# A change to a kernel

A Trainium2 kernel in Tile. Each change is traced through the code before it is run; then its result is given, and at the end why.

## The inputs

From the reference program:

~~~python
D_MODEL = 1024
BATCH = 1
SEQ = 256
DEPTH = 2
DIFF_QK_DIM = 64
DIFF_V_DIM = 2 * DIFF_QK_DIM
N_DIFF_HEADS = (D_MODEL // 2) // DIFF_V_DIM
DIFF_WIDTH = N_DIFF_HEADS * DIFF_V_DIM
SG_GROUP_DIM = 128
N_SG_GROUPS = (D_MODEL // 2) // SG_GROUP_DIM
SG_WIDTH = N_SG_GROUPS * SG_GROUP_DIM
MIX_WIDTH = DIFF_WIDTH + SG_WIDTH
CHUNK = 128
QK_COLS = N_DIFF_HEADS * 2 * DIFF_QK_DIM
IN_COLS = 2 * QK_COLS + DIFF_WIDTH + 2 * SG_WIDTH
ROPE_THETA = 10000.0
Q_BLOCK = 128
N_EXPERT_GROUPS = 4
EXPERTS_PER_GROUP = 8
N_EXPERTS = N_EXPERT_GROUPS * EXPERTS_PER_GROUP
TOP_K_IN_GROUP = 2
D_EXPERT = 512
DEEPNORM_ALPHA = (2.0 * DEPTH) ** 0.25
DEEPNORM_BETA = (8.0 * DEPTH) ** -0.25
LN_EPS = 1e-5
ADA_SCALE = 0.1
kernel_name = "hymba_diffattn_sgmlp_hmoe_deepnorm"
~~~

The reference program's inputs, by name, type and shape:

~~~text
x: float32 [1, 256, 1024]
c: float32 [1, 1024]
w_ada: float32 [2, 1024, 6144]
b_ada: float32 [2, 6144]
w_in: float32 [2, 1024, 2560]
lambda_q1: float32 [2, 64]
lambda_k1: float32 [2, 64]
lambda_q2: float32 [2, 64]
lambda_k2: float32 [2, 64]
subln_g: float32 [2, 128]
sg_ln_g: float32 [2, 4, 128]
sg_ln_b: float32 [2, 4, 128]
w_spatial: float32 [2, 4, 128, 128]
b_spatial: float32 [2, 4, 128]
w_out: float32 [2, 1024, 1024]
ln1_g: float32 [2, 1024]
ln1_b: float32 [2, 1024]
w_group: float32 [2, 1024, 4]
b_group: float32 [2, 4]
w_router: float32 [2, 4, 1024, 8]
b_router: float32 [2, 4, 8]
w_gate: float32 [2, 32, 1024, 512]
w_up: float32 [2, 32, 1024, 512]
w_down: float32 [2, 32, 512, 1024]
ln2_g: float32 [2, 1024]
ln2_b: float32 [2, 1024]
~~~

## The kernel

This version passes the check below. Parts that the changes do not touch are left out, as marked.

~~~python
import math
from contextlib import ExitStack
import concourse.bass as bass
import concourse.tile as tile
from concourse import mybir
from concourse._compat import with_exitstack
F32 = mybir.dt.float32
BF16 = mybir.dt.bfloat16
I32 = mybir.dt.int32
AF = mybir.ActivationFunctionType
ALU = mybir.AluOpType
AX = mybir.AxisListType
PSUM = bass.MemoryType.PSUM
P = 128
SLOTS = 64
RING = 16
UNCOND = 4
EPS = 1e-5
LNEXP = "natural_log_exp_and_others"
OFF = 1024.0
@with_exitstack
def kernel_body(
# ... lines 23 to 28 left out
):
    nc = tc.nc
    V, S, G, T = nc.vector, nc.scalar, nc.gpsimd, nc.tensor
    L = w_in.shape[0]
    D = x.shape[2]
    NT = x.shape[1]
    NTC = NT // P
    KD = D // P
    DE = w_gate.shape[3]
    KF = DE // P
    NE = w_gate.shape[1]
    NG = w_group.shape[2]
    EG = NE // NG
    NQ = NE // 4
    H = 4
    ALPHA = (2.0 * L) ** 0.25
    HALF = D // 2
    ctx.enter_context(tc.manual_schedule())
    ring = ctx.enter_context(tc.tile_pool(name="ring", bufs=1))
    const = ctx.enter_context(tc.tile_pool(name="const", bufs=1))
    small = ctx.enter_context(tc.tile_pool(name="small", bufs=2))
    rows = ctx.enter_context(tc.tile_pool(name="rows", bufs=2))
    pa = ctx.enter_context(tc.tile_pool(name="pa", bufs=2, space=PSUM))
    py = ctx.enter_context(tc.tile_pool(name="py", bufs=4, space=PSUM))
    pm = ctx.enter_context(tc.tile_pool(name="pm", bufs=2, space=PSUM))
    stream = []
    def add(key, src):
        stream.append((key, src))
    def add_k(keys_srcs):
        for hf in range(2):
            for key, w in keys_srcs:
                add(key + (hf,), w.rearrange("(p k) f -> p k f", k=KD)[:, 4 * hf:4 * hf + 4, :])
    def add_ada(l, qs):
        add_k([(("ada", l, q), w_ada[l][:, q * 512:(q + 1) * 512]) for q in qs])
    def add_in(l, secs):
        for s in secs:
            add_k([(("in", l, s), w_in[l][:, s * 512:(s + 1) * 512])])
    def add_out(l):
        for hf in (1, 0):
            for h in range(2):
                add(("out", l, h, hf), w_out[l][hf * 512:(hf + 1) * 512, h * 512:(h + 1) * 512]
                    .rearrange("(k p) f -> p k f", p=P))
    def add_experts(l):
        for e in range(0, NE, 2):
            for nm, w in (("gate", w_gate), ("up", w_up)):
                add_k([((nm, l, e + j), w[l, e + j]) for j in (0, 1)])
            for h in range(2):
                for j in (0, 1):
                    add(("down", l, e + j, h), w_down[l, e + j][:, h * 512:(h + 1) * 512]
                        .rearrange("(k p) f -> p k f", p=P))
    Q_, K_, V_, U_, VS_ = 0, 1, 2, 3, 4
# ... lines 80 to 95 left out
    slots = [ring.tile([P, 4 * 512], F32, tag=f"w{i}", name=f"w{i}") for i in range(RING)]
# ... lines 97 to 113 left out
    def done(*keys):
        done_keys.update(keys)
        while pos["done"] < len(stream) and stream[pos["done"]][0] in done_keys:
            held.pop(stream[pos["done"]][0])
            pos["done"] += 1
        pump()
    cT = const.tile([P, KD], F32, name="cT")
    nc.sync.dma_start(cT, c.rearrange("o (p k) -> (o p) k", k=KD))
    X = const.tile([P, NTC, KD, P], F32, name="X")
    hT = const.tile([P, KD, NT], F32, name="hT")
    def Xn(tci, half=None):
        v = X[:, tci] if half is None else X[:, tci, :, half * 64:(half + 1) * 64]
        return v.rearrange("t k p -> t p k")
    badac = const.tile([P, L, 6, KD], F32, name="badac")
    nc.sync.dma_start(badac, b_ada.rearrange("l (s p k) -> p l s k", s=6, k=KD))
    cos = const.tile([P, NTC, 32], F32, name="cos")
    nc.sync.dma_start(cos, rope_cos.rearrange("(c p) f -> p c f", p=P))
    sin = const.tile([P, NTC, 32], F32, name="sin")
    nc.sync.dma_start(sin, rope_sin.rearrange("(c p) f -> p c f", p=P))
    pump(6)
    for tci in range(NTC):
        nc.sync.dma_start(hT.rearrange("p k t -> p (k t)")[:, tci * D:(tci + 1) * D], x[0, tci * P:(tci + 1) * P, :])
    pump()
    ident = const.tile([P, P], F32, name="ident")
    G.memset(ident, 0.0)
    G.affine_select(ident, ident, pattern=[[-1, P]], base=0, channel_multiplier=1,
                    compare_op=ALU.not_equal, fill=1.0)
    identb = const.tile([P, P], BF16, name="identb")
    V.tensor_copy(identb, ident)
    maskb = const.tile([P, P], BF16, name="maskb")
    G.memset(maskb, 0.0)
    G.affine_select(maskb, maskb, pattern=[[-1, P]], base=0, channel_multiplier=1,
                    compare_op=ALU.is_ge, fill=-3.0e37)
    onesb = const.tile([P, P], BF16, name="onesb")
    G.memset(onesb, 1.0)
    upper = const.tile([P, P], BF16, name="upper")
    G.memset(upper, 1.0)
    G.affine_select(upper, upper, pattern=[[1, P]], base=0, channel_multiplier=-1,
                    compare_op=ALU.is_gt, fill=0.0)
    ones = const.tile([1, P], F32, name="ones")
    G.memset(ones, 1.0)
    iota = const.tile([P, SLOTS], F32, name="iota")
    G.iota(iota, pattern=[[1, SLOTS]], base=-int(OFF), channel_multiplier=0,
           allow_small_or_imprecise_dtypes=True)
    desc = const.tile([P, 8], F32, name="desc")
    G.iota(desc, pattern=[[-1, 8]], base=8, channel_multiplier=0, allow_small_or_imprecise_dtypes=True)
    onec = const.tile([P, 1], F32, name="onec")
    G.memset(onec, 1.0)
    dma = G.dma_start
    lncol = const.tile([P, 4, L, KD], F32, name="lncol")
    assert L == 2
    R_LN1G, R_LN1B, R_LN2G, R_LN2B, R_ADA, R_SG, R_BS, R_RT, NROW = 0, 2, 4, 6, 8, 12, 14, 15, 16
    rw3 = const.tile([P, D], BF16, name="rw3")
    pick3 = const.tile([P, 32], BF16, name="pick3")
    pick = const.tile([P, 32], F32, name="pick")
    V.tensor_tensor(pick, ident[:, 0:32], ident[:, 64:96], op=ALU.add)
    V.tensor_tensor(pick3, pick, ident[:, 96:128], op=ALU.add)
    four = const.tile([NROW, 4, 32], F32, name="four")
    V.tensor_copy(four, ident[0:NROW, 0:32].unsqueeze(1).to_broadcast([NROW, 4, 32]))
    rws = const.tile([NROW, 1], F32, name="rws")
    G.memset(rws, ALPHA)
    for r in (R_LN2G + L - 1, R_LN2B + L - 1):
        G.affine_select(rws, rws, pattern=[[0, 1]], base=-r, channel_multiplier=1,
                        compare_op=ALU.not_equal, fill=1.0)
    G.affine_select(rws, rws, pattern=[[0, 1]], base=R_ADA - 1, channel_multiplier=-1,
                    compare_op=ALU.is_ge, fill=1.0)
    sublnc = const.tile([P, L], F32, name="sublnc")
    selg = const.tile([P, 2], F32, name="selg")
    for i in range(2):
        V.tensor_tensor(selg[:, i:i + 1], ident[:, 64 * i:64 * i + 1], ident[:, 64 * i + 32:64 * i + 33], op=ALU.add)
    wrs = [const.tile([P, KD, NG + NE], F32, name=f"wr{l}") for l in range(L)]
    wTs = [const.tile([P, 4, P], F32, name=f"wT{l}") for l in range(L)]
    lam = const.tile([P, L], F32, name="lam")
    stage = {}
    def lam_init(l):
        return 0.8 - 0.6 * math.exp(-0.3 * l)
    def setup_loads(fp):
        rw = fp.tile([NROW, D], F32, tag="zu", name="rw")
# ... lines 192 to 205 left out
        lst = fp.tile([1, 4, L * 64], F32, tag="aT", name="lamst")
# ... lines 207 to 209 left out
        for l in range(L):
            wsp = fp.tile([P, 4, P], F32, tag="e", name=f"wsp{l}")
# ... lines 212 to 217 left out
        for l in range(L):
            st = fp.tile([P, 3 * P], F32, tag="aT", name=f"rst{l}")
# ... lines 220 to 225 left out
    def setup_compute():
        for l in range(L):
            wsp = stage.pop(("w", l))
            ps = pm.tile([P, 4, P], F32, tag="m", name=f"wTps{l}")
# ... lines 230 to 234 left out
        sm = const.tile([1, 2, L], F32, name="lamsm")
        V.tensor_reduce(sm, lst[:, 0::2, :].rearrange("o v (l f) -> o v l f", l=L), axis=AX.X, op=ALU.add)
        ex = const.tile([1, 2, L], F32, name="lamex")
        S.activation(ex, sm, AF.Exp)
        lr = const.tile([1, L], F32, name="lamrow")
# ... lines 240 to 242 left out
        ps = pm.tile([P, 512], F32, tag="m", name="lamps")
        T.matmul(ps[:, 0:L], ones, lr, start=True, stop=True)
        V.tensor_copy(lam, ps[:, 0:L])
    def split_rows(fp):
        rw = stage.pop("rw")
        V.tensor_scalar_mul(rw, rw, rws)
        for c0 in (0, 512):
            cs = slice(c0, c0 + 512)
            ps = pm.tile([P, 512], F32, tag="m", name="rwps")
# ... lines 252 to 254 left out
            r1 = fp.tile([P, 512], F32, tag="t2", name="rwr")
# ... lines 256 to 258 left out
            V.tensor_copy(rw3[96:P, cs], r1[96:P])
    def spread(ps, r, c0, n, start, stop):
        T.matmul(ps, pick3[:, r:r + 1].to_broadcast([P, ps.shape[0]]), rw3[:, c0:c0 + n], start=start, stop=stop)
    csl = const.tile([P, KD], F32, name="csl")
    S.activation(csl, cT, AF.Silu)
    csw = const.tile([P, KD, 32], F32, name="csw")
    V.tensor_copy(csw, csl.unsqueeze(2).to_broadcast([P, KD, 32]))
    S.preload_act_table_set(LNEXP)
    modc = const.tile([P, L, 4, KD], F32, name="modc")
    def ada_add(l, first, raw):
        src = 0 if first == 0 else 3
        V.tensor_tensor(modc[:, l, first:first + 2, :], raw, badac[:, l, src:src + 2, :], op=ALU.add)
    def ada_cols(l, first, base, pool):
        ps = pa.tile([P, 512], F32, tag="a", name=f"ada{l}_{base}")
# ... lines 273 to 278 left out
        r = pool.tile([P, 512], F32, tag="t2", name=f"adar{l}_{first}")
        S.copy(r, ps)
        raw = small.tile([P, 2, KD], F32, tag="adaraw", name=f"adaraw{l}_{first}")
        for k0 in (0, 4):
            tp = pm.tile([64, 4, 2, 2, 32], F32, tag="m", name="adaT")
# ... lines 284 to 289 left out
    def ada_cols_first(l, first, base, pool, x_in):
        raw = small.tile([P, 2, KD], F32, tag="adaraw", name=f"adaraw{l}_{first}")
        for q in range(4):
            ps = pa.tile([P, 512], F32, tag="a", name=f"ada{l}_{base}_{q}")
            for hf in range(2):
                w = held["ada", l, base + q, hf]
                for j in range(4):
                    T.matmul(ps[32 * j:32 * j + 32], csw[:, 4 * hf + j, :], w[:, j, :],
                             start=(hf == 0), stop=(hf == 1))
                done(("ada", l, base + q, hf))
            r = pool.tile([P, 512], F32, tag="t2", name=f"adar{l}_{first}_{q}")
            S.copy(r, ps)
            h = q % 2
            if q == 2:
                x_in()
            for k0 in (0, 4):
                tp = pm.tile([64, 4, 4, 32], F32, tag="m", name="adaT")
                for k in range(4):
                    T.transpose(tp[:, k].rearrange("p j c -> p (j c)"), r[:, k0 + k::KD], ident)
                V.tensor_reduce(raw[64 * h:64 * h + 64, q // 2, k0:k0 + 4], tp[:, :, :, 0], axis=AX.X, op=ALU.add)
        ada_add(l, first, raw)
    def gate_sum(l, base, which):
        ps = pa.tile([P, 512], F32, tag="a", name=f"gate{l}_{base}")
        for i in range(2):
            spread(ps[64 * i:64 * i + 32], R_ADA + 2 * l + which // 3, i * 512, 512, True, False)
        for k in range(0, KD, 2):
            for i in range(2):
                w = held["ada", l, base + i, k // 4]
                for j in range(2):
                    p0 = 64 * i + 32 * j
                    T.matmul(ps[p0:p0 + 32], csw[:, k + j, :], w[:, (k + j) % 4, :],
                             start=(k == 0 and j == 1), stop=(k == KD - 2))
            if k % 4 == 2:
                done(*[("ada", l, base + i, k // 4) for i in range(2)])
        return ps
    def gate_copy(l, which, ps, pool):
        r = pool.tile([P, 512], F32, tag="t2", name=f"gr{l}_{which}")
        S.copy(r, ps)
        return r
    def gate_finish(l, which, ps, pool, r=None):
        if r is None:
            r = gate_copy(l, which, ps, pool)
        full = rows.tile([P, D], F32, tag="row", name=f"gt{l}_{which}")
        for h in range(2):
            ps2 = pm.tile([P, 512], F32, tag="m", name="gtps")
            T.matmul(ps2, selg[:, h:h + 1].to_broadcast([P, P]), r, start=True, stop=True)
            S.activation(full[:, h * 512:(h + 1) * 512], ps2, AF.Identity, bias=onec)
        return full
    def rescale_step(h, r, op):
        ps = pm.tile([P, 512], F32, tag="m", name="rsps")
        spread(ps, r, h * 512, 512, True, True)
        for tci in range(NTC):
            V.tensor_tensor(Xn(tci, h), Xn(tci, h), ps.rearrange("t (p k) -> t p k", k=KD), op=op)
    def rescale(rg, rb):
        for h in range(2):
            rescale_step(h, rg, ALU.mult)
            rescale_step(h, rb, ALU.add)
    def affine_cols(l, sub):
        gc = small.tile([P, KD], F32, tag=f"gc{sub}", name=f"gc{l}_{sub}")
        bc = small.tile([P, KD], F32, tag=f"bc{sub}", name=f"bc{l}_{sub}")
        sh, sc = modc[:, l, 2 * sub, :], modc[:, l, 2 * sub + 1, :]
        V.tensor_scalar_add(gc, sc, 1.0)
        if sub == 0 and l == 0:
            V.tensor_copy(bc, sh)
            return gc, bc
        g, b = (lncol[:, 0, l], lncol[:, 1, l]) if sub else (lncol[:, 2, l - 1], lncol[:, 3, l - 1])
        V.tensor_tensor(bc, b, gc, op=ALU.mult)
        V.tensor_tensor(bc, bc, sh, op=ALU.add)
        V.tensor_tensor(gc, gc, g, op=ALU.mult)
        return gc, bc
    def rstd_of(dst, v, scale, shape, nm):
        ve = small.tile(shape, F32, tag="rs_v" + nm, name="rsv")
        V.tensor_scalar(ve, v, scale, EPS, op0=ALU.mult, op1=ALU.add)
        y = small.tile(shape, F32, tag="rs_y" + nm, name="rsy")
        S.activation(y, ve, AF.Ln)
        S.activation(y, y, AF.Exp, scale=-0.5)
        t = small.tile(shape, F32, tag="rs_t" + nm, name="rst")
        if shape[1] == 1:
            V.scalar_tensor_tensor(t, y, ve, y, op0=ALU.mult, op1=ALU.mult)
        else:
            V.tensor_tensor(t, y, y, op=ALU.mult)
            V.tensor_tensor(t, t, ve, op=ALU.mult)
        V.tensor_scalar(t, t, -0.5, 1.5, op0=ALU.mult, op1=ALU.add)
        V.tensor_tensor(dst, y, t, op=ALU.mult)
    def mean_rstd(st):
        mv = small.tile([P, 2], F32, tag="mv", name="mv")
        V.bn_aggr(mv, st)
        rs = small.tile([P, 1], F32, tag="rs", name="rs")
        rstd_of(rs, mv[:, 1:2], 1.0, [P, 1], "ln")
        return mv[:, 0:1], rs
    def normalise(tci):
        st = small.tile([P, 2, 6], F32, tag="bnst", name="bnst")
        flat = X[:, tci].rearrange("t k p -> t (k p)")
        for h in range(2):
            V.bn_stats(st[:, h, :], flat[:, h * 512:(h + 1) * 512])
        mu, rs = mean_rstd(st)
        V.tensor_scalar(flat, flat, mu, rs, op0=ALU.subtract, op1=ALU.mult)
    def normalise_psum(tci, ps):
        st = small.tile([P, 2, 6], F32, tag="bnst", name="bnst")
        for h in range(2):
            V.bn_stats(st[:, h, :], ps[h])
        mu, rs = mean_rstd(st)
        nm = small.tile([P, 1], F32, tag="nm", name="nm")
        V.scalar_tensor_tensor(nm, mu, -1.0, rs, op0=ALU.mult, op1=ALU.mult)
        S.activation(Xn(tci, 1), ps[1].rearrange("t (p k) -> t p k", k=KD), AF.Identity, scale=rs, bias=nm)
        V.tensor_scalar(Xn(tci, 0), ps[0].rearrange("t (p k) -> t p k", k=KD), mu, rs,
                        op0=ALU.subtract, op1=ALU.mult)
    def make_hT(gc, bc, tci):
        for kk in range(0, KD, 4):
            ps = pm.tile([P, 4, P], F32, tag="m", name="hTps")
            for k in range(4):
                T.transpose(ps[:, k, :], X[:, tci, kk + k, :], ident)
            for i in range(4):
                k = kk + i
                dst = hT[:, k, tci * P:(tci + 1) * P]
                if kk == 0:
                    V.tensor_scalar(dst, ps[:, i, :], gc[:, k:k + 1], bc[:, k:k + 1], op0=ALU.mult, op1=ALU.add)
                else:
                    S.activation(dst, ps[:, i, :], AF.Identity, scale=gc[:, k:k + 1], bias=bc[:, k:k + 1])
    def section(l, s, tci):
        ps = pa.tile([P, 512], F32, tag="a", name=f"sec{l}_{s}_{tci}")
        for k in range(KD):
            T.matmul(ps, hT[:, k, tci * P:(tci + 1) * P], held["in", l, s, k // 4][:, k % 4, :],
                     start=(k == 0), stop=(k == KD - 1))
            if tci == NTC - 1 and k % 4 == 3:
                done(("in", l, s, k // 4))
        return ps
    def mixing(l, fp, y_prev):
        gc, bc = affine_cols(l, 0)
        if l > 0:
            gsum1 = gate_sum(l, 4, 2)
            normalise_psum(0, y_prev[0])
        for tci in range(NTC):
            make_hT(gc, bc, tci)
            if tci == 0:
                if l > 0:
                    normalise_psum(1, y_prev[1])
# ... lines 427 to 432 left out
        qk = fp.tile([P, 2, H, NT], F32, tag="qk", name="qk")
        wT = wTs[l]
        rq = {}
        def rope(ps, which, tci):
            pv = ps.rearrange("t (m h f) -> t m h f", h=2, f=32)
            a = fp.tile([P, 8, 2, 32], F32, tag="t2", name="ropea")
            b = fp.tile([P, 8, 2, 32], F32, tag="t2", name="ropeb")
# ... lines 440 to 448 left out
        def qk_T(which, tci):
            a = rq.pop((which, tci))
            ps = pm.tile([P, H, P], F32, tag="m", name="qkTps")
            for h in range(H):
                T.transpose(ps[:, h, :], a[:, h * P:(h + 1) * P], ident)
            S.copy(qk[:, which, :, tci * P:(tci + 1) * P], ps)
        zv = fp.tile([P, NTC, 512], F32, tag="zv", name="zv")
        def vs_part(tci):
            ps = section(l, VS_, tci)
            S.activation(zv[:, tci, :], ps, AF.Gelu)
        def vs_norm():
            mv = small.tile([P, NTC, 4, 2], F32, tag="sgmv", name="sgmv")
            for tci in range(NTC):
                for g in range(4):
                    st = small.tile([P, 6], F32, tag="sgst", name="sgst")
                    V.bn_stats(st, zv[:, tci, g * P:(g + 1) * P])
                    V.bn_aggr(mv[:, tci, g, :], st)
            rs = small.tile([P, NTC, 4], F32, tag="sgrs", name="sgrs")
            rstd_of(rs.rearrange("p c g -> p (c g)"), mv[:, :, :, 1].rearrange("p c g -> p (c g)"), 1.0,
                    [P, NTC * 4], "sg")
            for tci in range(NTC):
                for g in range(4):
                    z = zv[:, tci, g * P:(g + 1) * P]
                    V.tensor_scalar(z, z, mv[:, tci, g, 0:1], rs[:, tci, g:g + 1], op0=ALU.subtract, op1=ALU.mult)
            for c0, op in ((0, ALU.mult), (512, ALU.add)):
                ps = pm.tile([P, 512], F32, tag="m", name="sgps")
                spread(ps, R_SG + l, c0, 512, True, True)
                for tci in range(NTC):
                    V.tensor_tensor(zv[:, tci, :], zv[:, tci, :], ps, op=op)
        kcols = [(0, P), (P, 3 * P)]
        es = {}
        def scores(h):
            s_ps = [py.tile([P, 512], F32, tag="s", name=f"s{h}_{m}") for m in range(2)]
# ... lines 482 to 489 left out
            mx = small.tile([P, 2, 2], F32, tag="mx", name="mx")
            e = fp.tile([P, 2, 3 * P], F32, tag="e", name=f"e{h}")
            sm = small.tile([P, 2, 2], F32, tag="smx", name="smx")
# ... lines 493 to 511 left out
        def a_T(h):
            e = es.pop(h)
            ps = pm.tile([P, 3, P], F32, tag="m", name="aTps")
            for i in range(3):
                T.transpose(ps[:, i, :], e[:, 0, i * P:(i + 1) * P], ident)
            t = fp.tile([P, 3, P], F32, tag="aT", name=f"aT{h}")
            V.tensor_copy(t, ps)
            aTs[h] = t
        def att(qc, vv):
            o_ps = pa.tile([P, 512], F32, tag="a", name=f"att{qc}")
            ov = o_ps.rearrange("t (h d) -> t h d", h=H)
            for h in range(H):
                vh = slice(h * P, (h + 1) * P)
                if qc == 0:
                    T.matmul(ov[:, h, :], aTs[h][:, 0, :], vv[:, 0, vh], start=True, stop=True)
                else:
                    T.matmul(ov[:, h, :], aTs[h][:, 1, :], vv[:, 0, vh], start=True, stop=False)
                    T.matmul(ov[:, h, :], aTs[h][:, 2, :], vv[:, 1, vh], start=False, stop=True)
            return ov
        def att_norm(ov, qc):
            ss = small.tile([P, H], F32, tag="attss", name="attss")
            at = fp.tile([P, H, P], F32, tag="t2", name=f"at{qc}")
            for h in range(H):
                S.activation(at[:, h, :], ov[:, h, :], AF.Square, accum_out=ss[:, h:h + 1])
            rs = small.tile([P, H], F32, tag="attrs", name="attrs")
            rstd_of(rs, ss, 1.0 / P, [P, H], "at")
            V.tensor_tensor(at, ov, rs.unsqueeze(2).to_broadcast([P, H, P]), op=ALU.mult)
            return at
        def att_T(qc, at):
            ps = pm.tile([P, H, P], F32, tag="m", name="attT")
            for h in range(H):
                T.transpose(ps[:, h, :], at[:, h, :], ident)
            V.tensor_scalar(cat[:, :, qc * P:(qc + 1) * P], ps, sublnc[:, l:l + 1], 1.0 - lam_init(l),
                            op0=ALU.mult, op1=ALU.mult)
        def spatial():
            for n in range(NTC):
                ps = py.tile([P, 512], F32, tag="s", name="mix")
                spread(ps, R_BS, l * 512, 512, True, True)
                for g in range(4):
                    T.matmul(ps[:, g * P:(g + 1) * P], zv[:, n, g * P:(g + 1) * P], wT[:, g, :],
                             start=False, stop=True, skip_group_check=True)
                zn = zu[:, :, n * P:(n + 1) * P]
                V.tensor_tensor(zn, zn, ps.rearrange("c (g t) -> c g t", g=4), op=ALU.mult)
        def u_part(g):
            ps = pa.tile([P, 512], F32, tag="a", name=f"u{g}")
            for k in range(KD):
                T.matmul(ps[:, 0:NT], held["in", l, U_, k // 4][:, k % 4, g * P:(g + 1) * P], hT[:, k, :],
                         start=(k == 0), stop=(k == KD - 1))
                if g == 3 and k % 4 == 3:
                    done(("in", l, U_, k // 4))
            S.activation(zu[:, g, :], ps[:, 0:NT], AF.Gelu)
# ... lines 563 to 568 left out
        zu = fp.tile([P, 4, NT], F32, tag="zu", name="zu")
# ... lines 570 to 579 left out
        u_part(0)
        if l > 0:
            for h in range(2):
                for r, op in ((R_LN2G, ALU.mult), (R_LN2B, ALU.add)):
                    ps = pm.tile([P, 512], F32, tag="m", name="rsps")
                    spread(ps, r + l - 1, h * 512, 512, True, True)
                    row = fp.tile([P, 512], F32, tag="t2", name="rsrow")
                    S.copy(row, ps)
                    for tci in range(NTC):
                        G.tensor_tensor(Xn(tci, h), Xn(tci, h), row.rearrange("t (p k) -> t p k", k=KD), op=op)
        vs_norm()
        u_part(1)
        u_part(2)
# ... lines 593 to 599 left out
        vv = fp.tile([P, NTC, 512], F32, tag="zv", name="vv")
# ... lines 601 to 611 left out
        cat = fp.tile([P, H, NT], F32, tag="qk", name="cat")
        ovs = [att(qc, vv) for qc in range(2)]
        o_ps = [[py.tile([P, 512], F32, tag="s", name=f"wo{tci}{h}") for h in range(2)] for tci in range(NTC)]
        def wo(tci, h, hf):
            w = held["out", l, h, hf]
            for kk in range(4):
                T.matmul(o_ps[tci][h], (cat, zu)[hf][:, kk, tci * P:(tci + 1) * P], w[:, kk, :],
                         start=(hf == 1 and kk == 0), stop=(hf == 0 and kk == 3))
            if tci == NTC - 1:
                done(("out", l, h, hf))
        for tci in range(NTC):
# ... lines 623 to 626 left out
        for tci in range(NTC):
# ... lines 628 to 631 left out
    def residual(tci, h, ps, gt, pool):
        t = pool.tile([P, 512], F32, tag="t2", name="res")
        V.tensor_tensor(t, ps, gt[:, h * 512:(h + 1) * 512], op=ALU.mult)
        xv = Xn(tci, h)
        V.tensor_tensor(xv, xv, t.rearrange("t (p k) -> t p k", k=KD), op=ALU.add)
    def one_hot_max(lg, n, nm):
        shape = [P, NTC, n]
        m = small.tile([P, NTC, 1], F32, tag="ohm" + nm, name="ohm" + nm)
        V.tensor_reduce(m, lg, axis=AX.X, op=ALU.max)
        oh = small.tile(shape, F32, tag="oh" + nm, name="oh" + nm)
        V.tensor_tensor(oh, lg, m.to_broadcast(shape), op=ALU.is_equal)
        V.tensor_tensor(oh, oh, desc[:, 0:n].unsqueeze(1).to_broadcast(shape), op=ALU.mult)
        f = small.tile([P, NTC, 1], F32, tag="ohf" + nm, name="ohf" + nm)
        V.tensor_reduce(f, oh, axis=AX.X, op=ALU.max)
        V.tensor_tensor(oh, oh, f.to_broadcast(shape), op=ALU.is_equal)
        return m, oh
    def routing(l, wr, fp):
        ada_cols(l, 2, 6, fp)
        gc, bc = affine_cols(l, 1)
        for tci in range(NTC):
            make_hT(gc, bc, tci)
        NL = NG + NE
        ps = pa.tile([P, 512], F32, tag="a", name="rt")
        lgp = ps[:, 0:NTC * NL].rearrange("p (c n) -> p c n", c=NTC)
        for tci in range(NTC):
            spread(lgp[:, tci], R_RT, l * NL, NL, True, False)
            for k in range(KD):
                T.matmul(lgp[:, tci], hT[:, k, tci * P:(tci + 1) * P], wr[:, k, :],
                         start=False, stop=(k == KD - 1))
        lg = small.tile([P, NTC, NL], F32, tag="lg", name="lg", bufs=1)
        V.tensor_copy(lg, lgp)
        gsum = gate_sum(l, 10, 5)
        gl = lg[:, :, 0:NG]
        gm, goh = one_hot_max(gl, NG, "g")
        gbs = [goh[:, tci, :].unsqueeze(2).to_broadcast([P, NG, EG]) for tci in range(NTC)]
        sh4 = [P, NTC, NG, EG]
        big = small.tile(sh4, F32, tag="big", name="big", bufs=1)
        for tci in range(NTC):
            V.tensor_tensor(big[:, tci], lg[:, tci, NG:].rearrange("p (g e) -> p g e", g=NG), gbs[tci], op=ALU.mult)
        sel = small.tile([P, NTC, EG], F32, tag="sel", name="sel")
# ... lines 672 to 675 left out
        both = small.tile([P, NTC, EG], F32, tag="both", name="both")
        V.tensor_tensor(both, o1, o2, op=ALU.add)
        mk = small.tile(sh4, BF16, tag="mk", name="mk")
        for tci in range(NTC):
            V.tensor_tensor(mk[:, tci], gbs[tci], both[:, tci, :].unsqueeze(1).to_broadcast([P, NG, EG]), op=ALU.mult)
        mkf = mk.rearrange("p c g e -> p c (g e)")
        ps3 = pa.tile([P, 512], F32, tag="a", name="rt3")
# ... lines 683 to 689 left out
        ge = small.tile([P, NTC, NG], F32, tag="ge", name="ge")
        V.tensor_tensor(ge, gl, gm.to_broadcast([P, NTC, NG]), op=ALU.subtract)
        S.activation(ge, ge, AF.Exp)
        d = small.tile([P, NTC, 1], F32, tag="dd", name="dd")
        V.tensor_tensor(d, m2, m1, op=ALU.subtract)
        S.activation(d, d, AF.Exp)
        posm = small.tile([P, NTC, NE], F32, tag="posm", name="posm")
        V.scalar_tensor_tensor(posm, mkf, -OFF, pos_ps, op0=ALU.mult, op1=ALU.add)
        def rest(pool):
            gp = small.tile([P, NTC, 1], F32, tag="gp", name="gp")
            V.tensor_reduce(gp, ge, axis=AX.X, op=ALU.add)
            V.reciprocal(gp, gp)
            w1 = small.tile([P, NTC, 1], F32, tag="w1", name="w1")
# ... lines 703 to 705 left out
            w2 = small.tile([P, NTC, 1], F32, tag="w2", name="w2")
# ... lines 707 to 710 left out
            comb = small.tile(sh4, F32, tag="comb", name="comb")
# ... lines 712 to 714 left out
            counts[l] = small.tile([1, NE], I32, tag="cn", name="cn")
            V.tensor_copy(counts[l], cnt_ps[0:1, :])
            ovc = small.tile([P, NTC, NE], F32, tag="ovc", name="ovc")
            V.tensor_scalar(ovc, pos_ps, float(SLOTS), None, op0=ALU.is_ge)
            V.tensor_tensor(ovc, ovc, combf, op=ALU.mult)
            cm = small.tile([P, 1], F32, tag="cm", name="cm")
            V.tensor_reduce(cm, cnt_ps, axis=AX.X, op=ALU.max)
            ci = small.tile([P, 1], I32, tag="ci", name="ci")
# ... lines 723 to 725 left out
    def experts(l, gc, bc, posm, rest, gsum, mp):
        Gs, Ws, XTs = {}, {}, {}
        def selection(q):
            g = mp.tile([P, NTC, 4 * SLOTS], F32, tag="G", name=f"G{q}")
            for tci in range(NTC):
                sh = [P, 4, SLOTS]
                V.tensor_tensor(g[:, tci, :].rearrange("p (e s) -> p e s", s=SLOTS), iota.unsqueeze(1).to_broadcast(sh),
                                posm[:, tci, 4 * q:4 * q + 4].unsqueeze(2).to_broadcast(sh), op=ALU.is_equal)
            Gs[q] = g
        def weights(q):
            w = mp.tile([P, NTC, 4 * SLOTS], F32, tag="W", name=f"W{q}")
            for tci in range(NTC):
                sh = [P, 4, SLOTS]
                V.tensor_tensor(w[:, tci, :].rearrange("p (e s) -> p e s", s=SLOTS),
                                Gs[q][:, tci, :].rearrange("p (e s) -> p e s", s=SLOTS),
                                comb[:, tci, 4 * q:4 * q + 4].unsqueeze(2).to_broadcast(sh), op=ALU.mult)
            Ws[q] = w
        def gather(q):
            g = Gs[q]
            for j in range(2):
                XTs[2 * q + j] = mp.tile([P, KD, P], F32, tag="XT", name=f"XT{2 * q + j}", bufs=3)
            for kk in range(0, KD, 2):
                ps = pm.tile([P, 2, 2, P], F32, tag="m", name="gps")
# ... lines 749 to 761 left out
        y = [[py.tile([P, 512], F32, tag="s", name=f"y{tci}{h}") for h in range(2)] for tci in range(NTC)]
        wts, eos = {}, {}
        def proj(i, nm):
            xt = XTs[i]
            ps = pa.tile([P, 512], F32, tag="a", name=f"{nm}{i}")
            for k in range(KD):
                for j in range(2):
                    T.matmul(ps[64 * j:64 * j + 64], xt[:, k, 64 * j:64 * j + 64],
                             held[nm, l, 2 * i + j, k // 4][:, k % 4, :], start=(k == 0), stop=(k == KD - 1))
                if k % 4 == 3:
                    done(*[(nm, l, 2 * i + j, k // 4) for j in range(2)])
            return ps
        def scatter(i, tci):
            wt, eo = (wts.pop(i), eos.pop(i)) if tci == NTC - 1 else (wts[i], eos[i])
            for h in range(2):
                T.matmul(y[tci][h], wt[:, tci, :], eo[:, h, :],
                         start=(i == 0), stop=(i == NE // 2 - 1))
        def add_x():
            for tci in range(NTC):
                for h in range(2):
                    T.matmul(y[tci][h], ident, Xn(tci, h), start=False, stop=False)
        def w_T(i):
            w = Ws[i // 2]
            ps = pm.tile([P, NTC, P], F32, tag="m", name="wtps")
            for tci in range(NTC):
                T.transpose(ps[:, tci, :], w[:, tci, (i % 2) * P:(i % 2 + 1) * P], ident)
            t = mp.tile([P, NTC, P], F32, tag="wt", name=f"wt{i}", bufs=1)
            S.copy(t, ps)
            wts[i] = t
# ... lines 791 to 793 left out
        comb, ovc, ci = rest(mp)
        gt2 = None
        weights(0)
        for i in range(NE // 2):
            gps = proj(i, "gate")
            sg = mp.tile([P, 512], F32, tag="sg", name=f"sg{i}", bufs=1)
# ... lines 800 to 806 left out
            a = mp.tile([P, 512], F32, tag="a", name=f"act{i}", bufs=1)
# ... lines 808 to 812 left out
            ps = pm.tile([P, KF, P], F32, tag="m", name="atps")
            for kk in range(KF):
                T.transpose(ps[:, kk, :], a[:, kk * P:(kk + 1) * P], ident)
            aT = mp.tile([P, KF, P], F32, tag="aT", name=f"eaT{i}", bufs=1)
            V.tensor_copy(aT, ps)
            if i > 0:
                scatter(i - 1, 1)
            w_T(i)
            if i % 2 == 1 and i // 2 + 1 < NQ:
                weights(i // 2 + 1)
            eo = mp.tile([P, 2, 512], F32, tag="eo", name=f"eo{i}", bufs=1)
            for h in range(2):
                ps = pm.tile([P, 512], F32, tag="m", name="dps")
                for kk in range(KF):
                    for j in range(2):
                        T.matmul(ps[64 * j:64 * j + 64], aT[:, kk, 64 * j:64 * j + 64],
                                 held["down", l, 2 * i + j, h][:, kk, :],
                                 start=(kk == 0), stop=(kk == KF - 1))
                V.tensor_tensor(eo[:, h, :], ps, gt2[:, h * 512:(h + 1) * 512], op=ALU.mult)
                done(*[("down", l, 2 * i + j, h) for j in range(2)])
            eos[i] = eo
            if i == NE // 2 - 3:
                rescale(R_LN1G + l, R_LN1B + l)
                if l + 1 == L:
                    for nm, r in (("g", R_LN2G), ("b", R_LN2B)):
                        if nm == "g":
                            fin[nm] = rows.tile([P, D], F32, tag="row", name="fing")
                        else:
                            fin[nm] = mp.tile([P, D], F32, tag="fin", name="finb", bufs=1)
                        for h in range(2):
                            ps = pm.tile([P, 512], F32, tag="m", name="finps")
                            spread(ps, r + l, h * 512, 512, True, True)
                            S.copy(fin[nm][:, h * 512:(h + 1) * 512], ps)
            if i == NE // 2 - 2:
                add_x()
        S.preload_act_table_set(LNEXP)
        for tci in range(NTC):
            scatter(NE // 2 - 1, tci)
        return y, ovc, ci, gt2
    def spill(l, ovc, ci, gt, y, mp):
        n = nc.values_load(ci[0:1, 0:1], min_val=0, max_val=NT)
        with tc.If(n > SLOTS):
            for tci in range(NTC):
                for h in range(2):
                    V.tensor_copy(Xn(tci, h), y[tci][h].rearrange("t (p k) -> t p k", k=KD))
            with tc.For_i(0, NE, 1) as e:
                for kk in range(KF):
                    f0 = kk * P
                    wg = mp.tile([P, KD, P], F32, tag="XT", name="ovg", bufs=3)
                    G.dma_start(wg, w_gate[l][bass.ds(e, 1), :, f0:f0 + P].rearrange(
                        "o (p k) f -> p (o k) f", k=KD))
                    wu = mp.tile([P, KD, P], F32, tag="XT", name="ovu", bufs=3)
                    G.dma_start(wu, w_up[l][bass.ds(e, 1), :, f0:f0 + P].rearrange(
                        "o (p k) f -> p (o k) f", k=KD))
                    wd = mp.tile([P, D], F32, tag="eo", name="ovd", bufs=1)
                    G.dma_start(wd, w_down[l][bass.ds(e, 1), f0:f0 + P, :].rearrange("o p f -> p (o f)"))
                    gps = pa.tile([P, 512], F32, tag="a", name="ovgp")
                    ups = pa.tile([P, 512], F32, tag="a", name="ovup")
                    for ps, w in ((gps, wg), (ups, wu)):
                        for k in range(KD):
                            T.matmul(ps[:, 0:NT], w[:, k, :], hT[:, k, :], start=(k == 0), stop=(k == KD - 1))
                    aT = mp.tile([P, NT], F32, tag="sg", name="ova", bufs=1)
                    S.activation(aT, gps[:, 0:NT], AF.Silu)
                    V.tensor_tensor(aT, aT, ups[:, 0:NT], op=ALU.mult)
                    for tci in range(NTC):
                        for h in range(2):
                            T.matmul(y[tci][h], aT[:, tci * P:(tci + 1) * P], wd[:, h * 512:(h + 1) * 512],
                                     start=(kk == 0), stop=(kk == KF - 1))
                for tci in range(NTC):
                    for h in range(2):
                        t = mp.tile([P, 512], F32, tag="t2", name="ovt")
                        V.tensor_scalar_mul(t, y[tci][h], ovc[:, tci, bass.ds(e, 1)])
                        V.tensor_tensor(t, t, gt[:, h * 512:(h + 1) * 512], op=ALU.mult)
                        xv = Xn(tci, h)
                        V.tensor_tensor(xv, xv, t.rearrange("t (p k) -> t p k", k=KD), op=ALU.add)
            for tci in range(NTC):
                for h in range(2):
                    T.matmul(y[tci][h], ident, Xn(tci, h), start=True, stop=True)
    y = None
    fin = {}
    for l in range(L):
        with tc.tile_pool(name=f"front{l}", bufs=2) as fp0:
            class FP:
                bufs = {"t2": 3, "qk": 1, "zv": 1, "e": 2, "aT": 4, "zu": 1}
                def tile(self, shape, dt, tag, name, bufs=None):
                    return fp0.tile(shape, dt, tag=tag, name=name + f"_{l}", bufs=bufs or self.bufs[tag])
            fp = FP()
            if l == 0:
                setup_loads(fp)
                def x_in():
                  for tci in range(NTC):
                    xn = hT.rearrange("p k t -> p (k t)")[:, tci * D:(tci + 1) * D]
                    (V.tensor_copy if tci else S.copy)(X[:, tci], xn.rearrange("t (p k) -> t k p", k=KD))
                ada_cols_first(0, 0, 0, fp, x_in)
            mixing(l, fp, y)
            gc, bc, posm, rest, gsum = routing(l, wrs[l], fp)
        with tc.tile_pool(name=f"moe{l}", bufs=2) as mp0:
            class MP:
                bufs = {"t2": 1, "G": 1, "W": 1}
                def tile(self, shape, dt, tag, name, bufs=None):
                    return mp0.tile(shape, dt, tag=tag, name=name + f"_{l}", bufs=bufs or self.bufs[tag])
            mp = MP()
            y, ovc, ci, gt2 = experts(l, gc, bc, posm, rest, gsum, mp)
            spill(l, ovc, ci, gt2, y, mp)
            S.preload_act_table_set(LNEXP)
            if l + 1 == L:
                for tci in range(NTC):
                    st = small.tile([P, 2, 6], F32, tag="bnst", name="bnst")
                    for h in range(2):
                        V.bn_stats(st[:, h, :], y[tci][h])
                    mu, rs = mean_rstd(st)
                    for h in range(2):
                        o = mp.tile([P, 512], F32, tag=("sg", "a")[h], name=f"o{tci}{h}", bufs=1)
                        c0 = slice(h * 512, (h + 1) * 512)
                        V.scalar_tensor_tensor(o, y[tci][h], mu, fin["g"][:, c0], op0=ALU.subtract, op1=ALU.mult)
                        V.scalar_tensor_tensor(o, o, rs, fin["b"][:, c0], op0=ALU.mult, op1=ALU.add)
                        (nc.sync if h else S).dma_start(out[0, tci * P:(tci + 1) * P, c0], o)
_INS = ['x', 'c', 'w_ada', 'b_ada', 'w_in', 'lambda_q1', 'lambda_k1', 'lambda_q2', 'lambda_k2', 'subln_g',
        'sg_ln_g', 'sg_ln_b', 'w_spatial', 'b_spatial', 'w_out', 'ln1_g', 'ln1_b', 'w_group', 'b_group',
        'w_router', 'b_router', 'w_gate', 'w_up', 'w_down', 'ln2_g', 'ln2_b']
_OUTS = [((1, 256, 1024), 'float32')]
def _rope_tables(seq, dim):
    import numpy as _np
    inv = 1.0 / (_np.float32(10000.0) ** (_np.arange(0, dim, 2, dtype=_np.float32) / _np.float32(dim)))
    ang = _np.arange(seq, dtype=_np.float32)[:, None] * inv[None, :].astype(_np.float32)
    return _np.cos(ang).astype(_np.float32), _np.sin(ang).astype(_np.float32)
def kernel(**inputs):
# ... lines 940 to 946 left out
    def take(name, a):
        arrays[f"in_{name}_dram"] = a
        args.append(nc.dram_tensor(f"in_{name}_dram", a.shape, _mybir.dt.from_np(a.dtype),
                                   kind="ExternalInput").ap())
# ... lines 951 to 955 left out
    for i, (shape, dtype) in enumerate(_OUTS):
        args.append(nc.dram_tensor(f"out_{i}_dram", shape, _mybir.dt.from_np(_np.dtype(dtype)),
# ... lines 958 to 963 left out
~~~

## The check

Each version is built for the chip and then run in the instruction-level simulator with its race detector on. The run must end, and the outputs must be finite and agree with the reference within bounds. A version can fail by a data race, a semaphore race, a deadlock, NaN or inf, wrong values, a read of memory that it has not written, or a refusal by the build. The simulator fills memory that was never written with NaN and refuses most reads of bytes that still belong to an earlier tile. Tile gives a tile its slot at its first write; tiles of one tag take their slots in the order in which the code first writes them, while other ready work may be reordered; a deadlock over slots is found when the kernel is built. The race detector takes semaphore waits and drains, with what follows from them, as order. Queue order serves between TensorE's matmuls and transposes, except in the row-tile case below; on another engine it does not order a compute instruction's write after an earlier compute instruction's read, whatever the distance. It also counts as data races, when nothing orders them, two engines on one PSUM bank and 32-partition quadrant, reads included; two matmuls from different row tiles of one tiling mode into one bank and quadrant; and two Pool instructions in which different Q7 cores both read or both write the same 16 partitions, the cores being counted from each operand's start partition. A wait on an engine's compute instruction covers its earlier compute instructions. Most reads of SBUF or PSUM bytes last written under another tensor's name are refused, padding included.

## Change 1, to the kernel above

~~~diff
--- before.py
+++ after.py
@@ -177,6 +177,8 @@
                         compare_op=ALU.not_equal, fill=1.0)
     G.affine_select(rws, rws, pattern=[[0, 1]], base=R_ADA - 1, channel_multiplier=-1,
                     compare_op=ALU.is_ge, fill=1.0)
+    fold = const.tile([P, NG + NE], F32, name="fold")
+    V.tensor_tensor(fold, ident[:, 0:NG + NE], ident[:, 64:64 + NG + NE], op=ALU.add)
     sublnc = const.tile([P, L], F32, name="sublnc")
     selg = const.tile([P, 2], F32, name="selg")
     for i in range(2):
@@ -384,10 +386,8 @@
             V.bn_stats(st[:, h, :], flat[:, h * 512:(h + 1) * 512])
         mu, rs = mean_rstd(st)
         V.tensor_scalar(flat, flat, mu, rs, op0=ALU.subtract, op1=ALU.mult)
-    def normalise_psum(tci, ps):
-        st = small.tile([P, 2, 6], F32, tag="bnst", name="bnst")
-        for h in range(2):
-            V.bn_stats(st[:, h, :], ps[h])
+    def normalise_psum(tci, ps, st):
+        V.bn_stats(st[:, 1, :], ps[1])
         mu, rs = mean_rstd(st)
         nm = small.tile([P, 1], F32, tag="nm", name="nm")
         V.scalar_tensor_tensor(nm, mu, -1.0, rs, op0=ALU.mult, op1=ALU.mult)
@@ -414,16 +414,16 @@
             if tci == NTC - 1 and k % 4 == 3:
                 done(("in", l, s, k // 4))
         return ps
-    def mixing(l, fp, y_prev):
+    def mixing(l, fp, y_prev, sts):
         gc, bc = affine_cols(l, 0)
         if l > 0:
             gsum1 = gate_sum(l, 4, 2)
-            normalise_psum(0, y_prev[0])
+            normalise_psum(0, y_prev[0], sts[0])
         for tci in range(NTC):
             make_hT(gc, bc, tci)
             if tci == 0:
                 if l > 0:
-                    normalise_psum(1, y_prev[1])
+                    normalise_psum(1, y_prev[1], sts[1])
                 q0 = section(l, Q_, 0)
                 if l > 0:
                     gt1 = gate_finish(l, 2, gsum1, fp)
@@ -456,7 +456,7 @@
         def vs_part(tci):
             ps = section(l, VS_, tci)
             S.activation(zv[:, tci, :], ps, AF.Gelu)
-        def vs_norm():
+        def vs_stats():
             mv = small.tile([P, NTC, 4, 2], F32, tag="sgmv", name="sgmv")
             for tci in range(NTC):
                 for g in range(4):
@@ -466,6 +466,8 @@
             rs = small.tile([P, NTC, 4], F32, tag="sgrs", name="sgrs")
             rstd_of(rs.rearrange("p c g -> p (c g)"), mv[:, :, :, 1].rearrange("p c g -> p (c g)"), 1.0,
                     [P, NTC * 4], "sg")
+            return mv, rs
+        def vs_norm(mv, rs):
             for tci in range(NTC):
                 for g in range(4):
                     z = zv[:, tci, g * P:(g + 1) * P]
@@ -577,6 +579,7 @@
         qk_T(1, 1)
         vs_part(1)
         S.preload_act_table_set(LNEXP)
+        mv, rs = vs_stats()
         u_part(0)
         if l > 0:
             for h in range(2):
@@ -587,8 +590,8 @@
                     S.copy(row, ps)
                     for tci in range(NTC):
                         G.tensor_tensor(Xn(tci, h), Xn(tci, h), row.rearrange("t (p k) -> t p k", k=KD), op=op)
-        vs_norm()
         u_part(1)
+        vs_norm(mv, rs)
         u_part(2)
         u_part(3)
         S.preload_act_table_set(LNEXP)
@@ -651,13 +654,20 @@
         for tci in range(NTC):
             make_hT(gc, bc, tci)
         NL = NG + NE
+        lgT = fp.tile([P, NT], F32, tag="zu", name="lgT")
+        G.memset(lgT, 0.0)
         ps = pa.tile([P, 512], F32, tag="a", name="rt")
-        lgp = ps[:, 0:NTC * NL].rearrange("p (c n) -> p c n", c=NTC)
+        for k in range(0, KD, 2):
+            for j in range(2):
+                T.matmul(ps[64 * j:64 * j + NL, 0:NT], wr[:, k + j, :], hT[:, k + j, :],
+                         start=(k == 0), stop=(k == KD - 2))
+        V.tensor_copy(lgT[0:NL], ps[0:NL, 0:NT])
+        S.copy(lgT[64:64 + NL], ps[64:64 + NL, 0:NT])
+        ps2 = pa.tile([P, 512], F32, tag="a", name="rt2")
+        lgp = ps2[:, 0:NTC * NL].rearrange("p (c n) -> p c n", c=NTC)
         for tci in range(NTC):
             spread(lgp[:, tci], R_RT, l * NL, NL, True, False)
-            for k in range(KD):
-                T.matmul(lgp[:, tci], hT[:, k, tci * P:(tci + 1) * P], wr[:, k, :],
-                         start=False, stop=(k == KD - 1))
+            T.matmul(lgp[:, tci], lgT[:, tci * P:(tci + 1) * P], fold, start=False, stop=True)
         lg = small.tile([P, NTC, NL], F32, tag="lg", name="lg", bufs=1)
         V.tensor_copy(lg, lgp)
         gsum = gate_sum(l, 10, 5)
@@ -771,9 +781,9 @@
                 if k % 4 == 3:
                     done(*[(nm, l, 2 * i + j, k // 4) for j in range(2)])
             return ps
-        def scatter(i, tci):
-            wt, eo = (wts.pop(i), eos.pop(i)) if tci == NTC - 1 else (wts[i], eos[i])
-            for h in range(2):
+        def scatter(i, tci, hs=(0, 1)):
+            wt, eo = wts[i], eos[i]
+            for h in hs:
                 T.matmul(y[tci][h], wt[:, tci, :], eo[:, h, :],
                          start=(i == 0), stop=(i == NE // 2 - 1))
         def add_x():
@@ -817,10 +827,13 @@
             V.tensor_copy(aT, ps)
             if i > 0:
                 scatter(i - 1, 1)
+                wts.pop(i - 1)
+                eos.pop(i - 1)
             w_T(i)
             if i % 2 == 1 and i // 2 + 1 < NQ:
                 weights(i // 2 + 1)
             eo = mp.tile([P, 2, 512], F32, tag="eo", name=f"eo{i}", bufs=1)
+            eos[i] = eo
             for h in range(2):
                 ps = pm.tile([P, 512], F32, tag="m", name="dps")
                 for kk in range(KF):
@@ -830,26 +843,20 @@
                                  start=(kk == 0), stop=(kk == KF - 1))
                 V.tensor_tensor(eo[:, h, :], ps, gt2[:, h * 512:(h + 1) * 512], op=ALU.mult)
                 done(*[("down", l, 2 * i + j, h) for j in range(2)])
-            eos[i] = eo
+                if i == NE // 2 - 1:
+                    for tci in range(NTC):
+                        scatter(i, tci, (h,))
+                    if h == 0:
+                        sts = [small.tile([P, 2, 6], F32, tag="bnst", name=f"bnst{tci}") for tci in range(NTC)]
+                        for tci in range(NTC):
+                            V.bn_stats(sts[tci][:, 0, :], y[tci][0])
             if i == NE // 2 - 3:
                 rescale(R_LN1G + l, R_LN1B + l)
-                if l + 1 == L:
-                    for nm, r in (("g", R_LN2G), ("b", R_LN2B)):
-                        if nm == "g":
-                            fin[nm] = rows.tile([P, D], F32, tag="row", name="fing")
-                        else:
-                            fin[nm] = mp.tile([P, D], F32, tag="fin", name="finb", bufs=1)
-                        for h in range(2):
-                            ps = pm.tile([P, 512], F32, tag="m", name="finps")
-                            spread(ps, r + l, h * 512, 512, True, True)
-                            S.copy(fin[nm][:, h * 512:(h + 1) * 512], ps)
             if i == NE // 2 - 2:
                 add_x()
         S.preload_act_table_set(LNEXP)
-        for tci in range(NTC):
-            scatter(NE // 2 - 1, tci)
-        return y, ovc, ci, gt2
-    def spill(l, ovc, ci, gt, y, mp):
+        return y, sts, ovc, ci, gt2
+    def spill(l, ovc, ci, gt, y, sts, mp):
         n = nc.values_load(ci[0:1, 0:1], min_val=0, max_val=NT)
         with tc.If(n > SLOTS):
             for tci in range(NTC):
@@ -888,8 +895,8 @@
             for tci in range(NTC):
                 for h in range(2):
                     T.matmul(y[tci][h], ident, Xn(tci, h), start=True, stop=True)
-    y = None
-    fin = {}
+                V.bn_stats(sts[tci][:, 0, :], y[tci][0])
+    y, sts = None, None
     for l in range(L):
         with tc.tile_pool(name=f"front{l}", bufs=2) as fp0:
             class FP:
@@ -904,7 +911,7 @@
                     xn = hT.rearrange("p k t -> p (k t)")[:, tci * D:(tci + 1) * D]
                     (V.tensor_copy if tci else S.copy)(X[:, tci], xn.rearrange("t (p k) -> t k p", k=KD))
                 ada_cols_first(0, 0, 0, fp, x_in)
-            mixing(l, fp, y)
+            mixing(l, fp, y, sts)
             gc, bc, posm, rest, gsum = routing(l, wrs[l], fp)
         with tc.tile_pool(name=f"moe{l}", bufs=2) as mp0:
             class MP:
@@ -912,21 +919,30 @@
                 def tile(self, shape, dt, tag, name, bufs=None):
                     return mp0.tile(shape, dt, tag=tag, name=name + f"_{l}", bufs=bufs or self.bufs[tag])
             mp = MP()
-            y, ovc, ci, gt2 = experts(l, gc, bc, posm, rest, gsum, mp)
-            spill(l, ovc, ci, gt2, y, mp)
+            y, sts, ovc, ci, gt2 = experts(l, gc, bc, posm, rest, gsum, mp)
+            spill(l, ovc, ci, gt2, y, sts, mp)
             S.preload_act_table_set(LNEXP)
             if l + 1 == L:
+                fg = mp.tile([P, D], F32, tag="XT", name="fing", bufs=3)
+                fb = []
+                for h in range(2):
+                    ps = pa.tile([P, 512], F32, tag="a", name="fingps")
+                    spread(ps, R_LN2G + l, h * 512, 512, True, True)
+                    S.copy(fg[:, h * 512:(h + 1) * 512], ps)
+                for h in range(2):
+                    fb.append(pm.tile([P, 512], F32, tag="m", name="finbps"))
+                    spread(fb[h], R_LN2B + l, h * 512, 512, True, True)
+                mr = []
                 for tci in range(NTC):
-                    st = small.tile([P, 2, 6], F32, tag="bnst", name="bnst")
-                    for h in range(2):
-                        V.bn_stats(st[:, h, :], y[tci][h])
-                    mu, rs = mean_rstd(st)
+                    V.bn_stats(sts[tci][:, 1, :], y[tci][1])
+                    mr.append(mean_rstd(sts[tci]))
+                for tci in range(NTC):
+                    mu, rs = mr[tci]
                     for h in range(2):
                         o = mp.tile([P, 512], F32, tag=("sg", "a")[h], name=f"o{tci}{h}", bufs=1)
-                        c0 = slice(h * 512, (h + 1) * 512)
-                        V.scalar_tensor_tensor(o, y[tci][h], mu, fin["g"][:, c0], op0=ALU.subtract, op1=ALU.mult)
-                        V.scalar_tensor_tensor(o, o, rs, fin["b"][:, c0], op0=ALU.mult, op1=ALU.add)
-                        (nc.sync if h else S).dma_start(out[0, tci * P:(tci + 1) * P, c0], o)
+                        V.scalar_tensor_tensor(o, y[tci][h], mu, fg[:, h * 512:(h + 1) * 512], op0=ALU.subtract, op1=ALU.mult)
+                        V.scalar_tensor_tensor(o, o, rs, fb[h], op0=ALU.mult, op1=ALU.add)
+                        (nc.sync if h else S).dma_start(out[0, tci * P:(tci + 1) * P, h * 512:(h + 1) * 512], o)
 _INS = ['x', 'c', 'w_ada', 'b_ada', 'w_in', 'lambda_q1', 'lambda_k1', 'lambda_q2', 'lambda_k2', 'subln_g',
         'sg_ln_g', 'sg_ln_b', 'w_spatial', 'b_spatial', 'w_out', 'ln1_g', 'ln1_b', 'w_group', 'b_group',
         'w_router', 'b_router', 'w_gate', 'w_up', 'w_down', 'ln2_g', 'ln2_b']
~~~

### Trace

**1. Hunks in order.**
- (a) New const `fold` [128, 36] fp32, from `ident` columns 0:36 and 64:100.
- (b) `normalise_psum` takes `st` from outside and computes only half 1 (tag `bnst`).
- (c) `mixing` passes `sts[0]`, `sts[1]`.
- (d) `vs_norm` is split into `vs_stats` (tags `sgmv`, `sgrs`, `sgst`) and `vs_norm(mv, rs)`.
- (e) `vs_stats` goes before `u_part(0)`, `vs_norm` after `u_part(1)`.
- (f) `routing`: new `lgT` (tag `zu`), PSUM tile `rt` (tag `a`) on partitions 0:36 and 64:100, one V copy and one S copy, new PSUM tile `rt2`, a matmul with `fold`.
- (g) `scatter` gets `hs`; the pops move to the caller.
- (h) The last `scatter` goes inside the `h` loop; two `bnst` tiles are written there; the `fin` block is removed.
- (i) `spill` rewrites `sts[tci][:, 0, :]` inside the `If`.
- (j) Tail: `fg` (tag `XT`), `fingps` (`pa`), `fb` (`pm`), `mr` list (tags `mv`, `rs`).

**2. Value of the new logits.** NG = 4, NE = 32, NL = 36, KD = 8. The loop runs k = 0, 2, 4, 6. For j = 0 it sums chunks 0, 2, 4, 6 into partitions 0:36, and for j = 1 chunks 1, 3, 5, 7 into partitions 64:100. Each output is `wr[:, k+j, :].T @ hT[:, k+j, :]`, shape [36, 256]. `fold[p, n]` is 1 at p = n and at p = n + 64, so `lgT[:, tok].T @ fold` adds the even and odd partial sums. Rows 36:64 and 100:128 of `lgT` meet zero rows of `fold`, and `G.memset(lgT, 0.0)` has written them, so no NaN enters.

**3. Two groups open in `rt`.** Does the `start=True` of j = 1 clear the bits of j = 0? The Trainium skill, "PSUM — Partial Sum Buffer", states that a first matmul clears the bank only over the quadrants it writes. j = 0 with M = 36 covers quadrants 0 and 1; j = 1 covers 2 and 3. The groups are independent. All operands start at SBUF partition 0 with K = 128, so both are one row tile.

**4. The two copies out of `rt`.** `V.tensor_copy(lgT[0:NL], ps[0:NL, 0:NT])` reads quadrants 0 and 1. `S.copy(lgT[64:64 + NL], ps[64:64 + NL, 0:NT])` reads quadrants 2 and 3. Is this two engines on one bank and quadrant? No: the sets {0, 1} and {2, 3} are disjoint. Does the V read overlap the last j = 1 matmul? That matmul writes quadrants 2 and 3 only, also disjoint. The starts, 0 and 64, are quadrant starts, and each copy keeps input and output on the same partitions. Both copies write `lgT` after the memset of the same tile, a dependency Tile tracks; the memset has one operand starting at partition 0.

**5. Groups in `rt2`.** tci = 0: `spread(..., True, False)` writes columns 0:36 and sets their bits, then the `fold` matmul adds. tci = 1: `spread` clears the bank's bits, writes columns 36:72, and its matmul adds. Group 0 is closed by `stop=True` before that clear, and its data stays.

**6. Slots of tag `a` in `routing` (2 slots).** Write order: `ada`, `rt`, `rt2`, `gsum`, `rt3`. `rt2` needs `ada` released; its reader `S.copy(r, ps)` is earlier. `gsum` needs `rt` released, after the two copies. `rt3` needs `rt2` released, after `V.tensor_copy(lg, lgp)`. Then `gsum` and `rt3` hold both slots, as in the old order `ada`, `rt`, `gsum`, `rt3`. No wait points forward.

**7. Tag `zu` (1 slot).** `lgT` is 1 KiB per partition under a 4 KiB tag. The printed readers of `zu` are `spatial` and `wo`, both inside `mixing`, which has returned before `routing`. The memset waits only on instructions traced earlier.

**8. `vs_stats` move.** It follows `vs_part(1)`, the writer of `zv[:, 1, :]`. `mv` and `rs` use `sgmv` and `sgrs`, allocated once per layer. Nothing printed between the two halves writes `zv`. `vs_norm` still precedes `u_part(2)`, `u_part(3)` and the left-out lines after them, so readers there see normalised `zv`. A wrong activation-table order costs loads; "ScalarE: Activation LUTs" in the Trainium skill says the back end places a load where one is needed.

**9. Scatter bookkeeping.** The loop body of `experts` is partly left out, including the `scatter(i - 1, 0)` call, which is not guessed at. In the printed lines the pops follow `scatter(i - 1, 1)`. At i = 1 they pop key 0, and at i = 15 key 14. At i = 15, `w_T(15)` sets `wts[15]` and `eos[i] = eo` is set before the `h` loop. For h = 0, `eo[:, 0, :]` is written, then `scatter(15, tci, (0,))` reads only that half, with `stop=True`. `add_x()` ran at i = 14. So `y[tci][0]` is complete when `bn_stats` reads it. h = 1 writes other tiles, hence other banks.

**10. Tag `bnst` (2 slots).** `sts[0]` and `sts[1]` take both slots at i = 15. They need the two earlier `bnst` tiles released, whose `bn_aggr` reads lie in `mixing`. In layer 1, `normalise_psum(0)` frees `sts[0]`, and `normalise_psum(1)` frees `sts[1]` right after `make_hT(gc, bc, 0)`. Could a `normalise` call allocate a third tile first? At tci = 0 the line after `make_hT` is `normalise_psum(1, ...)`, so none stands between. Both halves of each `sts` tile are written before `bn_aggr`.

**11. `sts` across the `If`.** The pool `small` outlives the `moe` pool. The tiles get their slots outside the block. Inside, the matmul with `start=True` rewrites `y[tci][0]` and the new `bn_stats` refreshes half 0. Untaken, the first statistics stand and match `y`. Half 1 is always computed afterwards. How the builder treats this write inside a conditional, the Trainium skill does not say; the dataflow is right on both paths.

**12. Tail.** `fg` is [128, 1024] fp32, 4096 B, equal to an `XT` tile [128, 8, 128], with `bufs=3` matching. Both halves are written by `S.copy`. `fb[0]` and `fb[1]` hold both `pm` slots, and no later `pm` tile is written. `mr` holds two `mv` and two `rs` tiles against `bufs=2`; the scratch tags of `rstd_of` release within each call. PSUM inputs: the first `scalar_tensor_tensor` has `y` in PSUM and `fg` in SBUF; the second has `o` in SBUF and `fb[h]` in PSUM. Each has one PSUM tensor input, the limit. Only VectorE reads `fb`. Rows `R_LN2G + 1` and `R_LN2B + 1` are those used before.

**13. Removed block and space.** The `fin` tag (4 KiB) goes and `fold` adds 144 B before padding, so SBUF use falls while the `moe` pool of layer 1 is open and elsewhere grows by `fold`. The removed waits guarded only `fin` and its `finps` tiles.

**14. Forecast.** No printed line leads to a fault. The riskiest new access is the pair of V and S reads from one bank of `rt`, closed by `ps[0:NL]` and `ps[64:64 + NL]` lying in disjoint quadrants. The remaining doubt concerns `sts` and the `XT` slot around the `If`. The version is expected to pass.

Verdict before the run: it passes the check (chance of passing: 72 in 100).

### Result

The version passed the check.

## Why change 1 passed

A near version failed with a data race:

~~~text
PsumBankConflict: PSUM bank conflict (core 0): PE WRITE(rt2_1146) and the earlier PE WRITE(rt2_1146) both use PSUM bank 0, partitions 0-31, and nothing orders them: the earlier instruction is PE instruction #460 and engine PE is only synchronized with PE instructions through #457. PSUM collision: two Tensor Engine matmuls from different row tiles (stationary operands at SBUF partitions 0 and 64, tiling mode 64x128) write the same PSUM bank quadrant (partitions 0-127 and 0-127) without ordering. The PE array runs different row tiles of one tiling mode concurrently; on trn2 this is NRT error 1004 (PSUM_COLLISION) at 4 or more fp32 columns per matmul and silently wrong sums at 1-2 columns.
[cut]
~~~

From that version to this one:

~~~diff
--- before.py
+++ after.py
@@ -178,4 +178,6 @@
     G.affine_select(rws, rws, pattern=[[0, 1]], base=R_ADA - 1, channel_multiplier=-1,
                     compare_op=ALU.is_ge, fill=1.0)
+    fold = const.tile([P, NG + NE], F32, name="fold")
+    V.tensor_tensor(fold, ident[:, 0:NG + NE], ident[:, 64:64 + NG + NE], op=ALU.add)
     sublnc = const.tile([P, L], F32, name="sublnc")
     selg = const.tile([P, 2], F32, name="selg")
@@ -653,4 +655,6 @@
             make_hT(gc, bc, tci)
         NL = NG + NE
+        lgT = fp.tile([P, NT], F32, tag="zu", name="lgT")
+        G.memset(lgT, 0.0)
         ps = pa.tile([P, 512], F32, tag="a", name="rt")
         for k in range(0, KD, 2):
@@ -658,5 +662,4 @@
                 T.matmul(ps[64 * j:64 * j + NL, 0:NT], wr[:, k + j, :], hT[:, k + j, :],
                          start=(k == 0), stop=(k == KD - 2))
-        lgT = fp.tile([P, NT], F32, tag="zu", name="lgT")
         V.tensor_copy(lgT[0:NL], ps[0:NL, 0:NT])
         S.copy(lgT[64:64 + NL], ps[64:64 + NL, 0:NT])
@@ -665,7 +668,5 @@
         for tci in range(NTC):
             spread(lgp[:, tci], R_RT, l * NL, NL, True, False)
-            for j in range(2):
-                T.matmul(lgp[:, tci], lgT[64 * j:64 * j + NL, tci * P:(tci + 1) * P],
-                         ident[64 * j:64 * j + NL, 64 * j:64 * j + NL], start=False, stop=(j == 1))
+            T.matmul(lgp[:, tci], lgT[:, tci * P:(tci + 1) * P], fold, start=False, stop=True)
         lg = small.tile([P, NTC, NL], F32, tag="lg", name="lg", bufs=1)
         V.tensor_copy(lg, lgp)
~~~

The weakest place was the sum of the two partial logits into `rt2`. The near version used two matmuls per `tci`, with stationary operands `lgT[64 * j:64 * j + NL, ...]` at SBUF partitions 0 and 64, both writing `lgp[:, tci]`. Its message names `rt2` and those two partitions, so these are likely the pair. The message states the rule, and the Trainium skill, "PSUM — Partial Sum Buffer", agrees: different row tiles may not write one bank and quadrant at once, and software has to synchronise them.

This version has one matmul, `T.matmul(lgp[:, tci], lgT[:, tci * P:(tci + 1) * P], fold, start=False, stop=True)`. Its operands start at partition 0 and span 128 rows, as do those of `spread`, so every write into `rt2` comes from one row tile. `fold` is 1 at p = n and p = n + 64, giving the same sum.

That matmul also reads rows 36:64 and 100:128 of `lgT`, which neither copy writes. `G.memset(lgT, 0.0)` writes them; the version without it was not run. The chip itself was not run.

The trace in hindsight. The forecast was right. Step 2 decided it: one 128-row matmul with `fold`, the spare rows zeroed. Step 3 tested row tiles for `rt` alone; step 5 checked the bits of `rt2` and never its row tiles, the risk that the near version exposed. Step 14 ranked the two `rt` copies riskiest. Step 7 missed a printed user of tag `zu` in layer 0: `rw` from `setup_loads`, which `split_rows` reads; it had to free the one slot before the tile `zu` was written, so the conclusion of step 7 stands. Steps 7, 8, 9 and 10 rested partly on left-out lines (other users of `zu` and `zv`, the `scatter(i - 1, 0)` call, callers of `normalise`). The pass settles, for the build and the simulator, the `bnst` and `XT` slots; whether the `If` was taken is not shown.

To carry over. When partial results on partitions 0 and 64 are summed by matmul into one PSUM tile, check the start partition of each stationary operand: different row tiles of one tiling mode into one bank and quadrant are unordered without a wait or a drain between them. If one full-height matmul replaces them, check who writes the rows in between.
